# A change to a kernel

A Trainium2 kernel in Tile. Each change is traced through the code before it is run; then its result is given, and at the end why.

## The inputs

From the reference program:

~~~python
D_MODEL = 2048
BATCH = 1
SEQ = 256
DEPTH = 1
CHUNK = 64
HEAD_DIM = 128
MIX_WIDTH = D_MODEL
N_HEADS_FOX = MIX_WIDTH // (2 * HEAD_DIM)
N_HEADS_SB = MIX_WIDTH // (2 * HEAD_DIM)
WIDTH_FOX = N_HEADS_FOX * HEAD_DIM
WIDTH_SB = N_HEADS_SB * HEAD_DIM
IN_COLS = 3 * WIDTH_FOX + N_HEADS_FOX + 3 * WIDTH_SB
D_FF = ((8 * D_MODEL // 3 + 255) // 256) * 256
CONV_WIDTH = 3
Q_BLOCK = 128
EPS = 1e-6
kernel_name = "fox_stickbreak_hybrid_convffn"
_drawn_inputs = setup_inputs
def setup_inputs(seed: int = 0) -> dict:
    key = jax.random.key(seed)
    ks = jax.random.split(key, 14)
    nrm = jax.random.normal
    f32 = jnp.float32
    return {
        "x": nrm(ks[0], (BATCH, SEQ, D_MODEL), f32),
        "attn_norm": 1.0 + 0.02 * nrm(ks[1], (DEPTH, D_MODEL), f32),
        "w_in": nrm(ks[2], (DEPTH, D_MODEL, IN_COLS), f32) * D_MODEL ** -0.5,
        "b_forget": 3.0 + 0.5 * nrm(ks[3], (DEPTH, N_HEADS_FOX), f32),
        "q_norm": 1.0 + 0.02 * nrm(ks[4], (DEPTH, HEAD_DIM), f32),
        "k_norm": 1.0 + 0.02 * nrm(ks[5], (DEPTH, HEAD_DIM), f32),
        "out_norm_fox": 1.0 + 0.02 * nrm(ks[6], (DEPTH, WIDTH_FOX), f32),
        "out_norm_sb": 1.0 + 0.02 * nrm(ks[7], (DEPTH, WIDTH_SB), f32),
        "w_out": nrm(ks[8], (DEPTH, MIX_WIDTH, D_MODEL), f32) * MIX_WIDTH ** -0.5,
        "ffn_norm": 1.0 + 0.02 * nrm(ks[9], (DEPTH, D_MODEL), f32),
        "w_up": nrm(ks[10], (DEPTH, D_MODEL, 2 * D_FF), f32) * D_MODEL ** -0.5,
        "conv_w": nrm(ks[11], (DEPTH, CONV_WIDTH, 2 * D_FF), f32) * CONV_WIDTH ** -0.5,
        "conv_b": 0.02 * nrm(ks[12], (DEPTH, 2 * D_FF), f32),
        "w_down": nrm(ks[13], (DEPTH, D_FF, D_MODEL), f32) * D_FF ** -0.5,
    }
def setup_inputs(seed=0):
    import zlib
    import numpy as np
    out = dict(_drawn_inputs(seed))
    spreads = {}
    factors = {'q_norm': 6.291,
     'k_norm': 5.396,
     'out_norm_fox': 5.074,
     'out_norm_sb': 5.313,
     'ffn_norm': 4.844,
     'conv_b': 5.169}
    for name, (base, spread) in spreads.items():
        noise = np.random.default_rng([zlib.crc32(name.encode()), seed]).standard_normal(out[name].shape)
        drawn = base * np.exp(spread * noise) if base else spread * noise
        out[name] = __import__('jax').numpy.asarray(drawn.astype(out[name].dtype))
    for name, factor in factors.items():
        out[name] = (out[name] * factor).astype(out[name].dtype)
    return out
~~~

## The kernel

This version passes the check below.

~~~python
from collections import deque
from contextlib import ExitStack
import concourse.bass as bass
import concourse.tile as tile
from concourse import mybir
from concourse._compat import with_exitstack
F32 = mybir.dt.float32
F32R = mybir.dt.float32r
AF = mybir.ActivationFunctionType
ALU = mybir.AluOpType
AX = mybir.AxisListType
P = 128
D = 2048
S = 256
NT = S // P
KT = D // P
HD = 128
NH = 8
WF = NH * HD
IN_COLS = 6 * WF + NH
DFF = 5632
NFT = DFF // P
EPS = 1e-6
BIG = -1.0e30
QSCALE = HD ** -0.5
C_ID, C_TRI, C_ONE = (P * i for i in range(3))
C_ROW = 3 * P
R_A, R_B, R_C, R_01, R_2, R_3, R_H = 0, 1, 2, 3, 4, 5, 6
C_MF = C_ROW + R_H + NH
C_MS, C_NTRI, C_NONE = (C_MF + P * i for i in range(1, 4))
C_COLS = C_MF + 4 * P
AHEAD = 200
WINDOW = 2
FFN_PARTS = [(0, 16), (16, 32), (32, 44)]
@with_exitstack
def hybrid_layer(
    ctx: ExitStack,
    tc: tile.TileContext,
    x: bass.AP,
    attn_norm: bass.AP,
    w_in: bass.AP,
    b_forget: bass.AP,
    q_norm: bass.AP,
    k_norm: bass.AP,
    out_norm_fox: bass.AP,
    out_norm_sb: bass.AP,
    w_out: bass.AP,
    ffn_norm: bass.AP,
    w_up: bass.AP,
    conv_w: bass.AP,
    conv_b: bass.AP,
    w_down: bass.AP,
    cst: bass.AP,
    out: bass.AP,
):
    nc = tc.nc
    act, dve = nc.scalar, nc.vector
    act.preload_act_table_set("natural_log_exp_and_others")
    xf = x.rearrange("b s d -> (b s) d")
    of = out.rearrange("b s d -> (b s) d")
    wi, wo, wu, wd = w_in[0], w_out[0], w_up[0], w_down[0]
    const = ctx.enter_context(tc.tile_pool(name="const", bufs=1))
    wpool = ctx.enter_context(tc.tile_pool(name="wpool", bufs=3))
    big = ctx.enter_context(tc.tile_pool(name="big", bufs=1))
    small = ctx.enter_context(tc.tile_pool(name="small", bufs=4))
    psa = ctx.enter_context(tc.tile_pool(name="psa", bufs=4, space=bass.MemoryType.PSUM))
    psb = ctx.enter_context(tc.tile_pool(name="psb", bufs=2, space=bass.MemoryType.PSUM))
    def f32(t):
        return t.bitcast(F32)
    NC2 = 2 * NFT
    cs = const.tile([P, C_MF], F32, name="cs")
    prow = const.tile([50, P], F32, name="prow")
    crow = const.tile([NC2, 4, P], F32, name="crow")
    bf = const.tile([P, NH], F32, name="bf")
    x2 = big.tile([P, NT, D], F32, name="x2")
    xt = [x2[:, t, :] for t in range(NT)]
    xp = xf.rearrange("(t p) d -> p t d", p=P)
    def load_x(k, n):
        nc.sync.dma_start(x2[:, :, k * P : (k + n) * P], xp[:, :, k * P : (k + n) * P])
    with tc.high_priority(offset=AHEAD):
        load_x(0, 2)
        nc.sync.dma_start(cs[:, :P], cst[:, :P])
        nc.sync.dma_start(prow[:KT, :], attn_norm[0].rearrange("(n p) -> n p", p=P))
    ident = cs[:, C_ID : C_ID + P]
    tri = cs[:, C_TRI : C_TRI + P]
    tri_one = cs[:, C_TRI : C_TRI + 2 * P]
    ones = cs[:, C_ONE : C_ONE + P]
    def row(i):
        return cs[:, C_ROW + i : C_ROW + i + 1]
    def load_parameters(masks):
        r0 = KT
        for src, n in (
            (ffn_norm, KT), (out_norm_fox, NH), (out_norm_sb, NH), (q_norm, 1), (k_norm, 1)
        ):
            nc.sync.dma_start(prow[r0 : r0 + n, :], src[0].rearrange("(n p) -> n p", p=P))
            r0 += n
        nc.sync.dma_start(cs[:, P:], cst[:, P:C_MF])
        nc.sync.dma_start(masks, cst[:, C_MF:])
        nc.sync.dma_start(bf, b_forget.to_broadcast([P, NH]))
        nc.sync.dma_start(crow[:, :3, :], conv_w[0].rearrange("w (n p) -> n w p", p=P))
        nc.sync.dma_start(crow[:, 3, :], conv_b[0].rearrange("(n p) -> n p", p=P))
    def rsqrt(out_, ss, scale, n):
        a = small.tile([P, n], F32, name="rs_a", tag=f"rs_a{n}")
        y = small.tile([P, n], F32, name="rs_y", tag=f"rs_y{n}")
        u = small.tile([P, n], F32, name="rs_u", tag=f"rs_u{n}")
        dve.tensor_scalar(a, ss, scale, EPS, op0=ALU.mult, op1=ALU.add)
        act.activation(y, a, AF.Ln)
        act.activation(y, y, AF.Exp, scale=-0.5)
        dve.tensor_tensor(u, a, y, op=ALU.mult)
        dve.tensor_tensor(u, u, y, op=ALU.mult)
        dve.tensor_scalar(u, u, -0.5, 1.5, op0=ALU.mult, op1=ALU.add)
        dve.tensor_tensor(out_, y, u, op=ALU.mult)
    pcol = const.tile([P, 50], F32, name="pcol")
    ga = const.tile([P, KT], F32, name="ga")
    g_ffn = pcol[:, KT : 2 * KT]
    g_fox, g_sb = pcol[:, 2 * KT : 2 * KT + NH], pcol[:, 2 * KT + NH : 2 * KT + 2 * NH]
    g_q, g_k = pcol[:, 48:49], pcol[:, 49:50]
    def columns(dst, rows, n):
        pp = psb.tile([P, 512], F32, name="pp", tag="t")
        nc.tensor.transpose(pp[:, :n], rows, ident[:n, :n])
        dve.tensor_copy(dst, pp[:, :n])
    hT = big.tile([P, KT, 2, S], F32R, name="hT")
    def transposed_split(k, g):
        ps = psb.tile([P, 2, S], F32, name="ps_x", tag="t")
        for j in range(2):
            for t in range(NT):
                nc.tensor.transpose(
                    ps[:, j, t * P : (t + 1) * P], xt[t][:, (k + j) * P : (k + j + 1) * P], ident
                )
        for j in range(2):
            i = k + j
            act.activation(hT[:, i, 0, :], ps[:, j, :], AF.Identity, scale=g[:, i : i + 1])
            dve.scalar_tensor_tensor(
                hT[:, i, 1, :], ps[:, j, :], g[:, i : i + 1], f32(hT[:, i, 0, :]),
                op0=ALU.mult, op1=ALU.subtract,
            )
    def sums_of_squares(ss, c):
        for t in range(NT):
            junk = tmp.tile([P, 512], F32, name="junk", tag="raw", bufs=4)
            act.activation(junk, xt[t][:, c * 512 : (c + 1) * 512], AF.Square, accum_out=ss[:, t, c : c + 1])
    def token_factors(ss, n):
        rstd = const.tile([P, NT], F32, name=f"rstd{n}")
        ssum = small.tile([P, NT], F32, name="ssum", tag="ssum")
        dve.tensor_reduce(ssum, ss, axis=AX.X, op=ALU.add)
        rsqrt(rstd, ssum, 1.0 / D, NT)
        dg = []
        for t in range(NT):
            dg.append(small.tile([P, P], F32, name="dg", tag="dg", bufs=2))
            dve.tensor_scalar(dg[t], ident, rstd[:, t : t + 1], None, op0=ALU.mult)
        return rstd, dg
    def in_every_partition(dg, n):
        R = const.tile([P, S], F32, name=f"R{n}")
        pr = psb.tile([P, S], F32, name="pr", tag="t")
        for t in range(NT):
            nc.tensor.matmul(pr[:, t * P : (t + 1) * P], ones, dg[t], start=t == 0, stop=t == NT - 1)
        dve.tensor_copy(R, pr)
        return R
    waiting = deque()
    def step():
        for g in list(waiting)[:WINDOW]:
            if next(g, g) is g:
                waiting.remove(g)
    def finish():
        while waiting:
            step()
    def weights(src, a, b):
        raw = wpool.tile([P, 2048], F32, name="w_raw", tag="w_raw")
        hi = wpool.tile([P, 2048], F32R, name="w_hi", tag="w_hi", bufs=2)
        lo = wpool.tile([P, 2048], F32R, name="w_lo", tag="w_lo", bufs=2)
        n = a * b
        r3 = raw[:, :n].rearrange("p (a b) -> p a b", a=a)
        with tc.high_priority(offset=AHEAD):
            nc.sync.dma_start(r3, src)
            act.copy(hi[:, :n], raw[:, :n])
            dve.tensor_tensor(lo[:, :n], raw[:, :n], f32(hi[:, :n]), op=ALU.subtract)
        return (
            hi[:, :n].rearrange("p (a b) -> p a b", a=a),
            lo[:, :n].rearrange("p (a b) -> p a b", a=a),
        )
    def rows_of(w, k0, n, c0, cols):
        return w[k0 * P : (k0 + n) * P, c0 : c0 + cols].rearrange("(k p) c -> p k c", p=P)
    def token_major(lhs, w, k0, nk, c0, cols, pieces=None, before=None):
        acc = [psa.tile([P, 512], F32, name=f"acc{t}", tag="acc") for t in range(NT)]
        k = 0
        for n in pieces or [4] * (nk // 4):
            if before:
                before(k, n)
            hi, lo = weights(rows_of(w, k0 + k, n, c0, cols), n, cols)
            for i in range(n):
                first, last = k + i == 0, k + i == nk - 1
                lh = lhs(k + i)
                for t in range(NT):
                    lhi = lh[:, 0, t * P : (t + 1) * P]
                    llo = lh[:, 1, t * P : (t + 1) * P]
                    o = acc[t][:, :cols]
                    nc.tensor.matmul(o, lhi, hi[:, i, :], start=first, stop=False)
                    nc.tensor.matmul(o, lhi, lo[:, i, :], start=False, stop=False)
                    nc.tensor.matmul(o, llo, hi[:, i, :], start=False, stop=last)
            k += n
            step()
        return acc
    n_acc = 0
    def feature_major(w, c0, spare):
        nonlocal n_acc
        pool, tag = (psa, "acc") if n_acc % 3 or not spare else (psb, "s")
        acc = pool.tile([P, 2, S], F32, name="pu", tag=tag)
        n_acc += 1
        for kh in range(2):
            hi, lo = weights(rows_of(w, 8 * kh, 8, c0, 2 * P), 8, 2 * P)
            for i in range(8):
                k = 8 * kh + i
                for j in range(2):
                    fs = slice(j * P, (j + 1) * P)
                    for n, (a, b) in enumerate(((hi, 0), (hi, 1), (lo, 0))):
                        nc.tensor.matmul(
                            acc[:, j, :], a[:, i, fs], hT[:, k, b, :],
                            start=k + j + n == 0, stop=k == KT - 1 and n == 2,
                            skip_group_check=True,
                        )
            step()
        return acc
    with ExitStack() as actx:
        at = actx.enter_context(tc.tile_pool(name="at", bufs=1))
        tmp = actx.enter_context(tc.tile_pool(name="tmp", bufs=2))
        def project(c0, cols, **kw):
            return token_major(lambda k: hT[:, k], wi, 0, KT, c0, cols, **kw)
        def scaled(dst, ps, t):
            act.activation(dst, ps, AF.Identity, scale=rstd1[:, t : t + 1])
        def to_heads(dst, rows, t, scale):
            ps = psb.tile([P, 4, P], F32, name="ps_h", tag="t")
            for h in range(4):
                nc.tensor.transpose(ps[:, h, :], rows[:, h * HD : (h + 1) * HD], ident)
            act.activation(dst[:, :, t * P : (t + 1) * P], ps, AF.Identity, scale=scale)
        def fox_rows(acc, dst, g):
            rows = []
            for t in range(NT):
                raw = tmp.tile([P, 512], F32, name="raw", tag="raw", bufs=4)
                scaled(raw, acc[t], t)
                rows.append(raw)
            for t in range(NT):
                raw = rows[t]
                r3 = raw.rearrange("p (h d) -> p h d", h=4)
                sq = tmp.tile([P, 512], F32, name="sq", tag="raw", bufs=4)
                dve.tensor_tensor(sq, raw, raw, op=ALU.mult)
                ss = small.tile([P, 4], F32, name="ss", tag="ss")
                dve.tensor_reduce(ss, sq.rearrange("p (h d) -> p h d", h=4), axis=AX.X, op=ALU.add)
                r = small.tile([P, 4], F32, name="r", tag="r")
                rsqrt(r, ss, 1.0 / HD, 4)
                dve.tensor_tensor(r3, r3, r.unsqueeze(2).to_broadcast([P, 4, HD]), op=ALU.mult)
            yield
            yield
            for t in range(NT):
                to_heads(dst, rows[t], t, g)
                yield
        oT = [at.tile([P, 2, S], F32R, name=f"oT{h}") for h in range(2 * NH - 4)]
        oT += [hT[:, KT - 4 + i] for i in range(4)]
        ssq = [at.tile([P, S], F32, name=f"ssq{i}") for i in range(2)]
        def attended(po, h, g, group):
            o = oT[group * NH + h]
            act.activation(o[:, 0, :], po, AF.Identity, scale=g[:, h : h + 1])
            dve.scalar_tensor_tensor(
                o[:, 1, :], po, g[:, h : h + 1], f32(o[:, 0, :]), op0=ALU.mult, op1=ALU.subtract
            )
            if h == 0:
                act.activation(ssq[group], po, AF.Square)
            else:
                sq = tmp.tile([P, S], F32, name="osq", tag="t1", bufs=3)
                act.activation(sq, po, AF.Square)
                dve.tensor_tensor(ssq[group], ssq[group], sq, op=ALU.add)
        def opening(k, n):
            if k % 4 and k > 2:
                return
            n = 2 if k < 4 else 4
            with tc.high_priority(offset=AHEAD):
                if k == 0:
                    columns(ga, prow[:KT, :], KT)
                else:
                    load_x(k, n)
                for j in range(k, k + n, 2):
                    transposed_split(j, ga)
        acc_q0 = project(0, 512, pieces=(2,) * 8, before=opening)
        masks = tmp.tile([P, 4 * P], F32, name="masks", tag="raw", bufs=4)
        load_parameters(masks)
        ss1 = const.tile([P, NT, 4], F32, name="ss1")
        for c in range(4):
            sums_of_squares(ss1, c)
        rstd1, dg1 = token_factors(ss1, 1)
        columns(pcol, prow, 50)
        identR = at.tile([P, P], F32R, name="identR")
        masksR = at.tile([P, 4 * P], F32R, name="masksR")
        dve.tensor_copy(identR, ident)
        dve.tensor_copy(masksR, masks)
        maskF, maskS, ntri = masksR[:, :P], masksR[:, P : 2 * P], masksR[:, 2 * P :]
        gq = const.tile([P, 1], F32, name="gq")
        dve.tensor_scalar(gq, g_q, QSCALE, None, op0=ALU.mult)
        def heads_tile(name):
            return at.tile([P, 4, S], F32, name=name, tag="qk", bufs=4)
        qT0 = heads_tile("qA0")
        waiting.append(fox_rows(acc_q0, qT0, gq))
        step()
        vA = at.tile([P, NT, WF], F32, name="vA")
        lf = at.tile([P, NT, NH], F32, name="lf")
        for j in range(3):
            acc = project(2 * WF + 344 * j, 344)
            n = 344 if j < 2 else 336
            for t in range(NT):
                scaled(vA[:, t, 344 * j : 344 * j + n], acc[t][:, :n], t)
                if j == 2:
                    dve.scalar_tensor_tensor(
                        lf[:, t, :], acc[t][:, 336:344], rstd1[:, t : t + 1], bf,
                        op0=ALU.mult, op1=ALU.add,
                    )
        chi = at.tile([P, S], F32R, name="chi")
        cL = at.tile([P, S], F32R, name="cL")
        cR = at.tile([P, S], F32, name="cR")
        def gates():
            la = tmp.tile([P, NT, NH], F32, name="la", tag="la")
            act.activation(la, lf, AF.Abs)
            act.activation(la, la, AF.Exp, scale=-1.0)
            act.activation(la, la, AF.Ln, bias=1.0)
            dve.scalar_tensor_tensor(lf, lf, 0.0, la, op0=ALU.min, op1=ALU.subtract)
            lrep = tmp.tile([P, NT, 16, NH], F32, name="lrep", tag="t1", bufs=3)
            for t in range(NT):
                dve.tensor_copy(lrep[:, t], lf[:, t, :].unsqueeze(1).to_broadcast([P, 16, NH]))
            yield
            pc = psb.tile([P, 512], F32, name="pc", tag="t")
            l0 = lrep[:, 0].rearrange("p a b -> p (a b)")
            l1 = lrep[:, 1].rearrange("p a b -> p (a b)")
            nc.tensor.matmul(pc[:, :S], l0, tri_one, start=True, stop=False)
            nc.tensor.matmul(pc[:, P:S], l1, tri, start=False, stop=True)
            clo = tmp.tile([P, S], F32, name="clo", tag="t1", bufs=3)
            act.copy(chi, pc[:, :S])
            dve.tensor_tensor(clo, pc[:, :S], f32(chi), op=ALU.subtract)
            ct = tmp.tile([P, S], F32, name="ct", tag="t1", bufs=3)
            dve.tensor_scalar(ct, clo, row(R_B), row(R_C), op0=ALU.mult, op1=ALU.add)
            dve.scalar_tensor_tensor(cL, f32(chi), row(R_A), ct, op0=ALU.mult, op1=ALU.add)
            ct2 = tmp.tile([P, S], F32, name="ct2", tag="t1", bufs=3)
            dve.tensor_scalar(ct2, clo, row(R_3), row(R_01), op0=ALU.mult, op1=ALU.add)
            dve.scalar_tensor_tensor(cR, f32(chi), row(R_2), ct2, op0=ALU.mult, op1=ALU.add)
        waiting.append(gates())
        step()
        def fox_head(h, qT, kT, first):
            while any(g in waiting for g in first):
                yield
            cRh = tmp.tile([P, S], F32R, name="cRh", tag="cRh")
            dve.tensor_scalar(cRh, cR, row(R_H + h), None, op0=ALU.mult)
            yield
            ps = psb.tile([P, 3, P], F32, name="ps_s", tag="s")
            q, k = qT[:, h % 4, :], kT[:, h % 4, :]
            s0, s1 = ps[:, 0, :], ps[:, 1:3, :].rearrange("p a b -> p (a b)")
            nc.tensor.matmul(s0, q[:, :P], k[:, :P], start=True, stop=False)
            nc.tensor.matmul(s1, q[:, P:], k, start=False, stop=False)
            nc.tensor.matmul(s0, identR, maskF, start=False, stop=False)
            nc.tensor.matmul(ps[:, 2, :], identR, maskF, start=False, stop=False)
            nc.tensor.matmul(s0, cL[:, :P], cRh[:, :P], start=False, stop=False)
            nc.tensor.matmul(s1, cL[:, P:], cRh, start=False, stop=True)
            nm = small.tile([P, NT], F32, name="nm", tag="nm")
            dve.tensor_reduce(nm[:, 0:1], s0, axis=AX.X, op=ALU.max, negate=True)
            dve.tensor_reduce(nm[:, 1:2], s1, axis=AX.X, op=ALU.max, negate=True)
            l = small.tile([P, NT], F32, name="l", tag="l")
            pr = tmp.tile([P, 3, P], F32, name="pr", tag="pr")
            p0, p1 = pr[:, 0, :], pr[:, 1:3, :].rearrange("p a b -> p (a b)")
            act.activation(p0, s0, AF.Exp, bias=nm[:, 0:1], accum_out=l[:, 0:1])
            act.activation(p1, s1, AF.Exp, bias=nm[:, 1:2], accum_out=l[:, 1:2])
            rl = small.tile([P, NT], F32, name="rl", tag="rl")
            dve.reciprocal(rl, l)
            dve.tensor_scalar(p0, p0, rl[:, 0:1], None, op0=ALU.mult)
            dve.tensor_scalar(p1, p1, rl[:, 1:2], None, op0=ALU.mult)
            yield
            yield
            pt = psb.tile([P, 3, P], F32, name="ps_p", tag="s")
            for i in range(3):
                nc.tensor.transpose(pt[:, i, :], pr[:, i, :], ident)
            pT = tmp.tile([P, 3, P], F32, name="pT", tag="pT")
            act.copy(pT, pt)
            yield
            po = psb.tile([P, S], F32, name="ps_o", tag="t")
            hs = slice(h * HD, (h + 1) * HD)
            nc.tensor.matmul(po, vA[:, 0, hs], pT[:, 0:2, :].rearrange("p a b -> p (a b)"), start=True, stop=False)
            nc.tensor.matmul(po[:, P:], vA[:, 1, hs], pT[:, 2, :], start=False, stop=True)
            attended(po, h, g_fox, 0)
        for half in range(2):
            if half:
                qT = heads_tile("qA1")
                waiting.append(fox_rows(project(512, 512), qT, gq))
                step()
            else:
                qT = qT0
            kT = heads_tile(f"kA{half}")
            waiting.append(fox_rows(project(WF + 512 * half, 512), kT, g_k))
            step()
            first = list(waiting)
            for h in range(4 * half, 4 * half + 4):
                waiting.append(fox_head(h, qT, kT, first))
        B0 = 3 * WF + NH
        R1 = in_every_partition(dg1, 1)
        R1q = const.tile([P, S], F32, name="R1q")
        dve.tensor_scalar(R1q, R1, QSCALE, None, op0=ALU.mult)
        def sb_heads(c0, scale, name):
            dst = heads_tile(name)
            for i in range(0, 4, 2):
                acc = feature_major(wi, c0 + i * P, False)
                dve.tensor_tensor(
                    dst[:, i : i + 2, :], acc, scale.unsqueeze(1).to_broadcast([P, 2, S]), op=ALU.mult
                )
            return dst
        def sb_head(h, qT, kT, v):
            q, k = qT[:, h % 4, :], kT[:, h % 4, :]
            ps = psb.tile([P, 3, P], F32, name="ps_z", tag="s")
            z0, z1 = ps[:, 0:2, :].rearrange("p a b -> p (a b)"), ps[:, 2, :]
            zz = ps.rearrange("p a b -> p (a b)")
            mm = nc.tensor.matmul
            mm(z0, k[:, :P], q, start=True, stop=False)
            mm(z1, k[:, P:], q[:, P:], start=False, stop=False)
            mm(ps[:, 0, :], identR, maskS, start=False, stop=False)
            mm(z1, identR, maskS, start=False, stop=True)
            e = tmp.tile([P, 3 * P], F32, name="e", tag="pr")
            act.activation(e, zz, AF.Abs)
            act.activation(e, e, AF.Exp, scale=-1.0)
            act.activation(e, e, AF.Ln, bias=1.0)
            sp = tmp.tile([P, 3 * P], F32, name="sp", tag="sp", bufs=1)
            dve.scalar_tensor_tensor(sp, zz, 0.0, e, op0=ALU.max, op1=ALU.add)
            sps = tmp.tile([P, 2, 3 * P], F32R, name="sps", tag="sps")
            act.copy(sps[:, 0, :], sp)
            dve.tensor_tensor(sps[:, 1, :], sp, f32(sps[:, 0, :]), op=ALU.subtract)
            yield
            for i in range(2):
                s = sps[:, i, :]
                mm(z0, ntri[:, :P], s[:, : 2 * P], start=False, stop=False, skip_group_check=True)
                mm(ps[:, 1, :], ntri[:, P:], s[:, 2 * P :], start=False, stop=False, skip_group_check=True)
                mm(z1, ntri[:, :P], s[:, 2 * P :], start=False, stop=i == 1, skip_group_check=True)
            w = tmp.tile([P, 3, P], F32, name="w", tag="pT")
            act.activation(w, ps, AF.Exp)
            yield
            po = psb.tile([P, S], F32, name="ps_o", tag="t")
            hs = slice((h % 4) * HD, (h % 4 + 1) * HD)
            mm(po, v[:, 0, hs], w[:, 0:2, :].rearrange("p a b -> p (a b)"), start=True, stop=False)
            mm(po[:, P:], v[:, 1, hs], w[:, 2, :], start=False, stop=True)
            attended(po, h, g_sb, 1)
        for half in range(2):
            qT = sb_heads(B0 + 512 * half, R1q, f"qB{half}")
            kT = sb_heads(B0 + WF + 512 * half, R1, f"kB{half}")
            v = at.tile([P, NT, 512], F32, name=f"vB{half}", tag="vB", bufs=1)
            acc = project(B0 + 2 * WF + 512 * half, 512)
            for t in range(NT):
                scaled(v[:, t, :], acc[t], t)
            for h in range(4 * half, 4 * half + 4):
                waiting.append(sb_head(h, qT, kT, v))
        ss2 = const.tile([P, NT, 4], F32, name="ss2")
        def next_rows(c):
            for k in range(4 * c, 4 * c + 4, 2):
                transposed_split(k, g_ffn)
            yield
        for group in range(2):
            rg = const.tile([P, NT], F32, name=f"rg{group}")
            if group == 1:
                finish()
            for c in range(4):
                acc = token_major(lambda k: oT[group * NH + k], wo, group * NH, NH, 512 * c, 512)
                if c == 0:
                    pg = psb.tile([P, NT], F32, name="pg", tag="t")
                    for t in range(NT):
                        nc.tensor.matmul(
                            pg[:, t : t + 1], ssq[group][:, t * P : (t + 1) * P], ones[:, 0:1],
                            start=t == 0, stop=t == NT - 1,
                        )
                    rsqrt(rg, pg, 1.0 / WF, NT)
                for t in range(NT):
                    xs = xt[t][:, c * 512 : (c + 1) * 512]
                    dve.scalar_tensor_tensor(
                        xs, acc[t], rg[:, t : t + 1], xs, op0=ALU.mult, op1=ALU.add
                    )
                if group == 1:
                    sums_of_squares(ss2, c)
                    waiting.append(next_rows(c))
    rstd2, dg2 = token_factors(ss2, 2)
    ccol = const.tile([P, 4, NC2], F32, name="ccol")
    R = None
    def convolution_parameters():
        for i in range(4):
            pc = psb.tile([P, 512], F32, name="pcc", tag="t")
            nc.tensor.transpose(pc[:, :NC2], crow[:, i, :], ident[:NC2, :NC2])
            dve.tensor_copy(ccol[:, i, :], pc[:, :NC2])
    ff = ctx.enter_context(tc.tile_pool(name="ff", bufs=2))
    nu = 4
    up = [ff.tile([P, 2, 2 + S], F32, name=f"up{i}") for i in range(nu)]
    for u in up:
        dve.memset(u[:, :, 0:2], 0.0)
    n_up = 0
    def convolved(ps, f0):
        nonlocal n_up
        u = up[n_up % nu]
        n_up += 1
        dve.tensor_tensor(u[:, :, 2:], ps, R.unsqueeze(1).to_broadcast([P, 2, S]), op=ALU.mult)
        a = ff.tile([P, 2, S], F32, name="cv", tag="cv", bufs=4)
        for j in range(2):
            f = f0 + j
            act.activation(
                a[:, j, :], u[:, j, 2:], AF.Identity,
                scale=ccol[:, 2, f : f + 1], bias=ccol[:, 3, f : f + 1],
            )
            for w in range(2):
                dve.scalar_tensor_tensor(
                    a[:, j, :], u[:, j, w : w + S], ccol[:, w, f : f + 1], a[:, j, :],
                    op0=ALU.mult, op1=ALU.add,
                )
        return a
    def up_pair(f0):
        nonlocal R
        acc = feature_major(wu, f0 * P, True)
        if R is None:
            R = in_every_partition(dg2, 2)
            convolution_parameters()
        return convolved(acc, f0)
    gT = {}
    for n_part, (f_lo, f_hi) in enumerate(FFN_PARTS):
        for f in range(f_lo, f_hi, 2):
            gate = up_pair(f)
            val = up_pair(NFT + f)
            act.activation(gate, gate, AF.Silu)
            dve.tensor_tensor(gate, gate, val, op=ALU.mult)
            g2 = ff.tile([P, 2, 2, S], F32R, name="g2", tag="g2", bufs=12)
            act.copy(g2[:, 0], gate)
            dve.tensor_tensor(g2[:, 1], gate, f32(g2[:, 0]), op=ALU.subtract)
            for j in range(2):
                gT[f + j] = g2[:, :, j, :]
        for c in range(4):
            acc = token_major(lambda k: gT[f_lo + k], wd, f_lo, f_hi - f_lo, 512 * c, 512)
            for t in range(NT):
                xs = xt[t][:, c * 512 : (c + 1) * 512]
                dve.tensor_tensor(xs, acc[t], xs, op=ALU.add)
                if n_part == len(FFN_PARTS) - 1:
                    nc.sync.dma_start(of[t * P : (t + 1) * P, c * 512 : (c + 1) * 512], xs)
def _constants():
    import numpy as np
    c = np.zeros((P, C_COLS), np.float32)
    i, j = np.arange(P)[:, None], np.arange(P)[None, :]
    c[:, C_ID : C_ID + P] = i == j
    c[:, C_TRI : C_TRI + P] = i <= j
    c[:, C_ONE : C_ONE + P] = 1.0
    c[:, C_NTRI : C_NTRI + P] = np.where(i >= j, -1.0, 0.0)
    c[:, C_NONE : C_NONE + P] = -1.0
    c[:, C_MF : C_MF + P] = np.where(j > i, BIG, 0.0)
    c[:, C_MS : C_MS + P] = np.where(i >= j, BIG, 0.0)
    p = np.arange(P)
    r = c[:, C_ROW:C_MF]
    r[:, R_A] = p < 8
    r[:, R_B] = (p >= 8) & (p < 16)
    r[:, R_C] = (p >= 16) & (p < 32)
    r[:, R_01] = p < 16
    r[:, R_2] = np.where((p >= 16) & (p < 24), -1.0, 0.0)
    r[:, R_3] = np.where((p >= 24) & (p < 32), -1.0, 0.0)
    for h in range(NH):
        r[:, R_H + h] = (p % NH == h) & (p < 32)
    return c
_INS = [
    "x", "attn_norm", "w_in", "b_forget", "q_norm", "k_norm", "out_norm_fox", "out_norm_sb",
    "w_out", "ffn_norm", "w_up", "conv_w", "conv_b", "w_down",
]
_OUTS = [((1, S, D), "float32")]
def kernel(**inputs):
    import numpy as _np
    import concourse.bacc as _bacc
    import concourse.tile as _tile
    from concourse import mybir as _mybir
    from concourse.bass_utils import run_bass_kernel_spmd as _run
    nc = _bacc.Bacc("TRN2", target_bir_lowering=False, num_devices=1)
    given = {name: _np.ascontiguousarray(inputs[name]) for name in _INS}
    given["cst"] = _constants()
    arrays, args = {}, []
    for name, a in given.items():
        arrays[f"in_{name}_dram"] = a
        args.append(nc.dram_tensor(f"in_{name}_dram", a.shape, _mybir.dt.from_np(a.dtype), kind="ExternalInput").ap())
    for i, (shape, dtype) in enumerate(_OUTS):
        dt = _mybir.dt.from_np(_np.dtype(dtype))
        args.append(nc.dram_tensor(f"out_{i}_dram", shape, dt, kind="ExternalOutput").ap())
    with _tile.TileContext(nc) as tc:
        hybrid_layer(tc, *args)
    r = _run(nc, [arrays], core_ids=[0])
    got = tuple(r.results[0][f"out_{i}_dram"] for i in range(len(_OUTS)))
    return got[0]
~~~

## The check

Each version is built for the chip and then run in the instruction-level simulator with its race detector on. The run must end, and the outputs must be finite and agree with the reference within bounds. A version can fail by a data race, a semaphore race, a deadlock, NaN or inf, wrong values, a read of memory that it has not written, or a refusal by the build. The simulator fills memory that was never written with NaN and refuses most reads of bytes that still belong to an earlier tile. Tile gives a tile its slot at its first write; tiles of one tag take their slots in the order in which the code first writes them, while other ready work may be reordered; a deadlock over slots is found when the kernel is built. The race detector takes semaphore waits and drains, with what follows from them, as order. Queue order serves between TensorE's matmuls and transposes, except in the row-tile case below; on another engine it does not order a compute instruction's write after an earlier compute instruction's read, whatever the distance. It also counts as data races, when nothing orders them, two engines on one PSUM bank and 32-partition quadrant, reads included; two matmuls from different row tiles of one tiling mode into one bank and quadrant; and two Pool instructions in which different Q7 cores both read or both write the same 16 partitions, the cores being counted from each operand's start partition. A wait on an engine's compute instruction covers its earlier compute instructions. Most reads of SBUF or PSUM bytes last written under another tensor's name are refused, padding included.

## Change 1, to the kernel above

~~~diff
--- before.py
+++ after.py
@@ -63,7 +63,7 @@
     wpool = ctx.enter_context(tc.tile_pool(name="wpool", bufs=3))
     big = ctx.enter_context(tc.tile_pool(name="big", bufs=1))
     small = ctx.enter_context(tc.tile_pool(name="small", bufs=4))
-    psa = ctx.enter_context(tc.tile_pool(name="psa", bufs=4, space=bass.MemoryType.PSUM))
+    psa = ctx.enter_context(tc.tile_pool(name="psa", bufs=2, space=bass.MemoryType.PSUM))
     psb = ctx.enter_context(tc.tile_pool(name="psb", bufs=2, space=bass.MemoryType.PSUM))
     def f32(t):
         return t.bitcast(F32)
@@ -180,7 +180,7 @@
     def rows_of(w, k0, n, c0, cols):
         return w[k0 * P : (k0 + n) * P, c0 : c0 + cols].rearrange("(k p) c -> p k c", p=P)
     def token_major(lhs, w, k0, nk, c0, cols, pieces=None, before=None):
-        acc = [psa.tile([P, 512], F32, name=f"acc{t}", tag="acc") for t in range(NT)]
+        acc = psa.tile([P, NT, 512], F32, name="acc", tag="acc")
         k = 0
         for n in pieces or [4] * (nk // 4):
             if before:
@@ -192,35 +192,39 @@
                 for t in range(NT):
                     lhi = lh[:, 0, t * P : (t + 1) * P]
                     llo = lh[:, 1, t * P : (t + 1) * P]
-                    o = acc[t][:, :cols]
+                    o = acc[:, t, :cols]
                     nc.tensor.matmul(o, lhi, hi[:, i, :], start=first, stop=False)
                     nc.tensor.matmul(o, lhi, lo[:, i, :], start=False, stop=False)
                     nc.tensor.matmul(o, llo, hi[:, i, :], start=False, stop=last)
             k += n
             step()
         return acc
-    n_acc = 0
-    def feature_major(w, c0, spare):
-        nonlocal n_acc
-        pool, tag = (psa, "acc") if n_acc % 3 or not spare else (psb, "s")
-        acc = pool.tile([P, 2, S], F32, name="pu", tag=tag)
-        n_acc += 1
+    def feature_major(w, c0, pool, tag):
+        acc = pool.tile([P, 2, 512], F32, name="pu", tag=tag)
         for kh in range(2):
             hi, lo = weights(rows_of(w, 8 * kh, 8, c0, 2 * P), 8, 2 * P)
             for i in range(8):
                 k = 8 * kh + i
                 for j in range(2):
-                    fs = slice(j * P, (j + 1) * P)
-                    for n, (a, b) in enumerate(((hi, 0), (hi, 1), (lo, 0))):
-                        nc.tensor.matmul(
-                            acc[:, j, :], a[:, i, fs], hT[:, k, b, :],
-                            start=k + j + n == 0, stop=k == KT - 1 and n == 2,
-                            skip_group_check=True,
-                        )
+                    nc.tensor.matmul(
+                        acc[:, j, :], hi[:, i, j * P : (j + 1) * P],
+                        hT[:, k].rearrange("p a b -> p (a b)"), start=k == 0, stop=False,
+                    )
+                for j in range(2):
+                    nc.tensor.matmul(
+                        acc[:, j, S:], lo[:, i, j * P : (j + 1) * P], hT[:, k, 0, :],
+                        start=False, stop=k == KT - 1,
+                    )
             step()
         return acc
+    def summed(pool, acc, tag, **kw):
+        t2 = pool.tile([P, 2, S], F32, name="t2", tag=tag, **kw)
+        act.copy(t2, acc[:, :, S:])
+        dve.tensor_tensor(t2, acc[:, :, :S], t2, op=ALU.add)
+        return t2
     with ExitStack() as actx:
         at = actx.enter_context(tc.tile_pool(name="at", bufs=1))
+        pss = actx.enter_context(tc.tile_pool(name="pss", bufs=2, space=bass.MemoryType.PSUM))
         tmp = actx.enter_context(tc.tile_pool(name="tmp", bufs=2))
         def project(c0, cols, **kw):
             return token_major(lambda k: hT[:, k], wi, 0, KT, c0, cols, **kw)
@@ -235,7 +239,7 @@
             rows = []
             for t in range(NT):
                 raw = tmp.tile([P, 512], F32, name="raw", tag="raw", bufs=4)
-                scaled(raw, acc[t], t)
+                scaled(raw, acc[:, t, :], t)
                 rows.append(raw)
             for t in range(NT):
                 raw = rows[t]
@@ -304,10 +308,10 @@
             acc = project(2 * WF + 344 * j, 344)
             n = 344 if j < 2 else 336
             for t in range(NT):
-                scaled(vA[:, t, 344 * j : 344 * j + n], acc[t][:, :n], t)
+                scaled(vA[:, t, 344 * j : 344 * j + n], acc[:, t, :n], t)
                 if j == 2:
                     dve.scalar_tensor_tensor(
-                        lf[:, t, :], acc[t][:, 336:344], rstd1[:, t : t + 1], bf,
+                        lf[:, t, :], acc[:, t, 336:344], rstd1[:, t : t + 1], bf,
                         op0=ALU.mult, op1=ALU.add,
                     )
         chi = at.tile([P, S], F32R, name="chi")
@@ -345,7 +349,7 @@
             cRh = tmp.tile([P, S], F32R, name="cRh", tag="cRh")
             dve.tensor_scalar(cRh, cR, row(R_H + h), None, op0=ALU.mult)
             yield
-            ps = psb.tile([P, 3, P], F32, name="ps_s", tag="s")
+            ps = pss.tile([P, 3, P], F32, name="ps_s", tag="s")
             q, k = qT[:, h % 4, :], kT[:, h % 4, :]
             s0, s1 = ps[:, 0, :], ps[:, 1:3, :].rearrange("p a b -> p (a b)")
             nc.tensor.matmul(s0, q[:, :P], k[:, :P], start=True, stop=False)
@@ -368,7 +372,7 @@
             dve.tensor_scalar(p1, p1, rl[:, 1:2], None, op0=ALU.mult)
             yield
             yield
-            pt = psb.tile([P, 3, P], F32, name="ps_p", tag="s")
+            pt = pss.tile([P, 3, P], F32, name="ps_p", tag="s")
             for i in range(3):
                 nc.tensor.transpose(pt[:, i, :], pr[:, i, :], ident)
             pT = tmp.tile([P, 3, P], F32, name="pT", tag="pT")
@@ -399,14 +403,15 @@
         def sb_heads(c0, scale, name):
             dst = heads_tile(name)
             for i in range(0, 4, 2):
-                acc = feature_major(wi, c0 + i * P, False)
+                acc = feature_major(wi, c0 + i * P, psa, "acc")
+                t2 = summed(tmp, acc, "t2", bufs=1)
                 dve.tensor_tensor(
-                    dst[:, i : i + 2, :], acc, scale.unsqueeze(1).to_broadcast([P, 2, S]), op=ALU.mult
+                    dst[:, i : i + 2, :], t2, scale.unsqueeze(1).to_broadcast([P, 2, S]), op=ALU.mult
                 )
             return dst
         def sb_head(h, qT, kT, v):
             q, k = qT[:, h % 4, :], kT[:, h % 4, :]
-            ps = psb.tile([P, 3, P], F32, name="ps_z", tag="s")
+            ps = pss.tile([P, 3, P], F32, name="ps_z", tag="s")
             z0, z1 = ps[:, 0:2, :].rearrange("p a b -> p (a b)"), ps[:, 2, :]
             zz = ps.rearrange("p a b -> p (a b)")
             mm = nc.tensor.matmul
@@ -443,7 +448,7 @@
             v = at.tile([P, NT, 512], F32, name=f"vB{half}", tag="vB", bufs=1)
             acc = project(B0 + 2 * WF + 512 * half, 512)
             for t in range(NT):
-                scaled(v[:, t, :], acc[t], t)
+                scaled(v[:, t, :], acc[:, t, :], t)
             for h in range(4 * half, 4 * half + 4):
                 waiting.append(sb_head(h, qT, kT, v))
         ss2 = const.tile([P, NT, 4], F32, name="ss2")
@@ -468,7 +473,7 @@
                 for t in range(NT):
                     xs = xt[t][:, c * 512 : (c + 1) * 512]
                     dve.scalar_tensor_tensor(
-                        xs, acc[t], rg[:, t : t + 1], xs, op0=ALU.mult, op1=ALU.add
+                        xs, acc[:, t, :], rg[:, t : t + 1], xs, op0=ALU.mult, op1=ALU.add
                     )
                 if group == 1:
                     sums_of_squares(ss2, c)
@@ -482,6 +487,7 @@
             nc.tensor.transpose(pc[:, :NC2], crow[:, i, :], ident[:NC2, :NC2])
             dve.tensor_copy(ccol[:, i, :], pc[:, :NC2])
     ff = ctx.enter_context(tc.tile_pool(name="ff", bufs=2))
+    psf = ctx.enter_context(tc.tile_pool(name="psf", bufs=1, space=bass.MemoryType.PSUM))
     nu = 4
     up = [ff.tile([P, 2, 2 + S], F32, name=f"up{i}") for i in range(nu)]
     for u in up:
@@ -491,7 +497,8 @@
         nonlocal n_up
         u = up[n_up % nu]
         n_up += 1
-        dve.tensor_tensor(u[:, :, 2:], ps, R.unsqueeze(1).to_broadcast([P, 2, S]), op=ALU.mult)
+        t2 = summed(ff, ps, "t2")
+        dve.tensor_tensor(u[:, :, 2:], t2, R.unsqueeze(1).to_broadcast([P, 2, S]), op=ALU.mult)
         a = ff.tile([P, 2, S], F32, name="cv", tag="cv", bufs=4)
         for j in range(2):
             f = f0 + j
@@ -506,13 +513,16 @@
                 )
         return a
     def up_pair(f0):
-        nonlocal R
-        acc = feature_major(wu, f0 * P, True)
+        nonlocal R, n_pair
+        pool, tag = (psf, "pu") if n_pair % 3 == 2 else (psa, "acc")
+        n_pair += 1
+        acc = feature_major(wu, f0 * P, pool, tag)
         if R is None:
             R = in_every_partition(dg2, 2)
             convolution_parameters()
         return convolved(acc, f0)
     gT = {}
+    n_pair = 0
     for n_part, (f_lo, f_hi) in enumerate(FFN_PARTS):
         for f in range(f_lo, f_hi, 2):
             gate = up_pair(f)
@@ -526,11 +536,11 @@
                 gT[f + j] = g2[:, :, j, :]
         for c in range(4):
             acc = token_major(lambda k: gT[f_lo + k], wd, f_lo, f_hi - f_lo, 512 * c, 512)
-            for t in range(NT):
-                xs = xt[t][:, c * 512 : (c + 1) * 512]
-                dve.tensor_tensor(xs, acc[t], xs, op=ALU.add)
-                if n_part == len(FFN_PARTS) - 1:
-                    nc.sync.dma_start(of[t * P : (t + 1) * P, c * 512 : (c + 1) * 512], xs)
+            xs = x2[:, :, c * 512 : (c + 1) * 512]
+            dve.tensor_tensor(xs, acc, xs, op=ALU.add)
+            if n_part == len(FFN_PARTS) - 1:
+                for t in range(NT):
+                    nc.sync.dma_start(of[t * P : (t + 1) * P, c * 512 : (c + 1) * 512], xs[:, t, :])
 def _constants():
     import numpy as np
     c = np.zeros((P, C_COLS), np.float32)
~~~

### Trace

1. The hunks, in order.
- `psa` goes from `bufs=4` to `bufs=2`.
- `token_major` uses one tile `[P, NT, 512]` of tag "acc", two banks, sliced `acc[:, t, :cols]`.
- `feature_major` takes its pool and tag as arguments and uses a tile `[P, 2, 512]`. It has new matmuls and new `start`/`stop` flags, and `skip_group_check` is gone.
- New `summed` adds the two halves of each bank into an SBUF tile `t2`.
- New PSUM pool `pss` (bufs 2) inside `actx` takes tag "s" from `psb`.
- Readers change from `acc[t]` to `acc[:, t, ...]`.
- `sb_heads` calls `summed(tmp, acc, "t2", bufs=1)`.
- New PSUM pool `psf` (bufs 1) after `actx` closes; `convolved` calls `summed(ff, ps, "t2")`; `n_pair` picks the pool.
- The final residual add becomes one instruction over both `t`, and the stores slice `xs[:, t, :]`.

2. PSUM count. The Trainium skill, page "PSUM — Partial Sum Buffer", gives 8 banks of 2 KiB per partition. "acc" is 2×512×4 = 4096 B, two banks, times 2 slots: 4 banks. `psb` keeps only tag "t", at most 2048 B, times 2: 2 banks. `pss` holds `[P, 3, P]` = 1536 B padded to one bank, times 2: 2 banks. Attention total: 8. `pss` closes with `actx`, and `psf` takes 4096 B × 1 = 2 banks. FFN total: 4+2+2 = 8. Both phases fit exactly.

3. Is tag "s" used after `pss` closes? `finish()` at `group == 1` drains every `sb_head`. The generators left afterwards are `next_rows`, which uses `psb` tag "t" and `hT` only. The first `psf` tile, at `n_pair == 2`, begins with `start=k == 0`, so stale bits in those banks are cleared.

4. `token_major` flags. `acc[:, 0, :]` fills bytes 0–2047 and `acc[:, 1, :]` bytes 2048–4095, one bank each. At k+i = 0, `start=first` for t=1 clears only the second bank, leaving the group of t=0 intact. With `cols` = 344 the output stays inside its bank, and readers take `:n` and `336:344`, all written.

5. `feature_major` arithmetic. `hT[:, k]` is `[P, 2, S]`, contiguous, so the rearranged operand is 512 columns: hi tokens in 0–255, lo tokens in 256–511. The output `acc[:, j, :]` is 512 fp32, one bank. At k=0, j=0 starts bank 0 and j=1 starts bank 1, writing W_hi·h_hi and W_hi·h_lo. Then `acc[:, j, S:]` receives W_lo·h_hi with `start=False`; the bits of columns 256–511 were just set, so it adds. At k=8 (kh=1, i=0) no start is set and all add. At k=15 the lo matmul carries `stop` for each bank. `summed` gives hi·hi + (hi·lo + lo·hi), the same three terms as before.

6. Does the group check refuse without `skip_group_check`? The old layout had two groups in one bank with a single start. Now each bank has one start on its first matmul and one stop on its last, the stop covering only columns 256–511. The passing `fox_head` has this form unskipped: `po` starts whole and stops on `po[:, P:]`. The printed flags form one well-bracketed group per bank; the checker's own lines are not printed.

7. Operands of `summed`. `act.copy(t2, acc[:, :, S:])` reads PSUM with a step of 512 elements inside the tile's 1024-element row and writes all of `t2`. `dve.tensor_tensor(t2, acc[:, :, :S], t2)` has one PSUM input and one SBUF input. ScalarE and VectorE read the same banks: can they overlap? The add reads `t2`, which the copy writes, so it waits for the copy to complete. The next matmul into the slot waits for the tile's release. The final `dve.tensor_tensor(xs, acc, xs)` has shapes `[P, 2, 512]` on all three operands and one PSUM input spanning two banks of one tile.

8. Slot deadlock on "acc" with 2 slots. Before, 4 slots held two `token_major` results; now 2 slots hold two. Are readers traced before the third tile? `acc_q0` is read by `fox_rows` at the `step()` right after `append`, when `waiting` holds only it. For `kA0`, `gates` finished on its second step and the window reaches the new generator at once. For `qA1`: four `fox_head`s are queued, and `project(512, 512)` gives 4 steps, so `fox_rows` sits behind remaining heads. `project(WF+512)` takes the second slot and gives 4 more steps.

9. Running that window. After `kA0`'s first step the queue is [K0, h0..h3]. K0 needs 4 more steps (s1–s4, removed at s4); h0 sees K0 gone at s4 and needs 6 steps, s4–s9. h1 runs s5–s10, h2 s10–s15, h3 s11–s16. Q1 is appended before s5 and K1 before s10. Q1 enters the window at s16, K1 at s17. The third "acc" tile, from the first `feature_major` of `sb_heads`, is written after s10, before those readers are traced.

10. Does that deadlock where the old code did not? In the old code Q1 and K1 held all 4 slots, and `feature_major(..., False)` chose `psa` as well (`not spare`). So its tile also had to wait for Q1's release, and that builds, since ready work traced later is reordered ahead. The chain to Q1's release runs through "raw" slots only: `scaled(raw, ...)` does not depend on anything that `feature_major` writes. New tiles release a whole pair at once, which needs both `scaled` calls, two of four "raw" slots, with `masks` and K0's rows already released. K1's two `scaled` calls can follow Q1's `sq` tiles, which are transient. The second `feature_major` tile waits for K1 or for the first, and `summed` frees the first through "t2", whose single slot is released by the next multiply into `dst`. `dst` needs a "qk" slot, freed by h0–h3, which use `pss` and `psb`, not `psa`. The second `t2` follows the first multiply. No cycle forms.

11. FFN order. n_pair 0, 1 take `psa`, 2 takes `psf`, 5 reuses it. Each tile is consumed by `convolved` directly after its matmuls. `n_pair = 0` is bound before the first `up_pair`. "t2" in `ff` has 2 slots, each released by the multiply into `u`.

12. SBUF. Constant pools, in KiB: `wpool` 56, `big` 48, `const` about 9, `small` about 2.5, so about 115. FFN: `up` 8.1, `cv` 8, `g2` 48, `t2` 4, total about 183. Attention: `at` has oT 24, ssq 2, identR 0.5, masksR 2, qk 16, vA 8, chi/cL/cR 3, vB 4, about 59.6. `tmp` has raw 8, t1 3, cRh 2, pr 3, pT 3, sp 1.5, sps 6, la 0.1, new t2 2, about 28.6. In bytes: 57344+49152+60992+29312 = 196800, plus `const` 9184 and `small` 2560, so 208544 against about 212800 usable. It fits with roughly 4 KiB left.

13. Weighing. No certain fault appears. The possible ones are a refusal (group check, SBUF margin) and then a slot deadlock. The riskiest new access is the partial accumulate into `acc[:, j, S:]`, closed by `start=k == 0` on the full-bank matmul before it. The version is expected to pass.

Verdict before the run: it passes the check (chance of passing: 77 in 100).

### Result

The version passed the check. It also gave the right result on a Trainium2 chip.

## Why change 1 passed

A near version deadlocked:

~~~text
DeadlockException: Deadlock detected!
Tile w_hi_1448 (needed by I-1451, InstTensorCopy from kernel.py::174) is waiting for a slot of tag 'w_hi' (without tag= or offset=, a tile's tag is its name) of pool 'wpool' (bufs=2); all of that tag's slots are held by w_hi_1343, w_hi_1399.
Tile pu_1341 (needed by I-1348, InstMatmult from kernel.py::209) is waiting for a slot of tag 'acc' of pool 'psa' (bufs=2); all of that tag's slots are held by acc_1146, acc_990.
[cut]
~~~

From that version to this one:

~~~diff
--- before.py
+++ after.py
@@ -405,5 +405,5 @@
             for i in range(0, 4, 2):
                 acc = feature_major(wi, c0 + i * P, psa, "acc")
-                t2 = summed(tmp, acc, "raw", bufs=4)
+                t2 = summed(tmp, acc, "t2", bufs=1)
                 dve.tensor_tensor(
                     dst[:, i : i + 2, :], t2, scale.unsqueeze(1).to_broadcast([P, 2, S]), op=ALU.mult
~~~

The tight place is tag "acc", now `bufs=2`. The projections for `qA1` and `kA1` hold both slots when the first `feature_major` of `sb_heads` asks for a third. Only `scaled(raw, acc[:, t, :], t)` in `fox_rows` frees them. With `WINDOW = 2` those calls are traced at s14 and s15, after the first `summed`, which follows s12.

The deciding rule comes from the check's statement, not from a skill page: tiles of one tag are first written in code order. `summed(tmp, acc, "t2", bufs=1)` gives `t2` its own tag, so the later-traced `raw` writes may run ahead of it and free the slots.

The near version put `t2` in "raw". The `raw` writes then had to follow `act.copy(t2, ...)`. That copy needs `pu`, and `pu` needs a slot that only those `raw` writes release. The message shows `pu_1341` waiting on `acc_1146` and `acc_990`, likely those two projections. It names no "raw" tile before the cut. `w_hi_1448` is likely a consequence: the stalled matmuls never release `w_hi_1343` and `w_hi_1399`.

The original kernel has the same late readers. There `sb_heads` multiplied PSUM straight into `dst` and wrote no "raw" tile.

The trace in hindsight. Step 10 decided it: `scaled(raw, ...)` depends on nothing `feature_major` writes. That holds because `t2` has its own tag; the step never named the order rule.

Step 9 is false: "needs 6 steps, s4–s9". `fox_head` has 4 yields after its wait, so 5 steps: h0 s4–s8, h1 s5–s9, h2 s9–s13, h3 s10–s14. "Q1 enters the window at s16, K1 at s17" should be s14 and s15.

Step 10 is false in one place: the `dst` slot "freed by h0–h3". `qB0` is first written before `qA1` and takes the unused third "qk" slot.

Step 6 rested on unprinted checker lines. The pass settles it, the SBUF margin and the slot deadlock.

Step 12 undercounts `up`. Each `up{i}` name is its own tag in `ff` (`bufs=2`), so the four take about 16.1 KiB, not 8.1, and the FFN total is about 191 KiB, not 183. Attention stays the larger phase.

To carry over. When a change adds a temporary tile to an existing tag, find that tag's writes that deferred generators trace later, and check whether the new tile's producer waits for a slot that only those writes release.
